# A change to a kernel

A Trainium2 kernel in Tile. Each change is traced through the code before it is run; then its result is given, and at the end why.

## The reference

~~~python
import jax, jax.numpy as jnp
from jax import lax
import numpy as np
D_MODEL = 1024
BATCH = 1
SEQ = 256
DEPTH = 2
MIX_WIDTH = D_MODEL
POOL_WIDTH = MIX_WIDTH // 2
POOL_WINDOWS = (2, 4, 8, 16)
N_POOL_GROUPS = len(POOL_WINDOWS)
POOL_GROUP = POOL_WIDTH // N_POOL_GROUPS
ATTN_WIDTH = MIX_WIDTH - POOL_WIDTH
HEAD_DIM = 64
N_HEADS = ATTN_WIDTH // HEAD_DIM
N_KV_HEADS = 2
GQA_GROUP = N_HEADS // N_KV_HEADS
WINDOW = 128
BLOCK = 128
Q_OFF = POOL_WIDTH
K_OFF = Q_OFF + N_HEADS * HEAD_DIM
V_OFF = K_OFF + N_KV_HEADS * HEAD_DIM
IN_WIDTH = V_OFF + N_KV_HEADS * HEAD_DIM
N_KEYS = 128
N_EXPERTS = N_KEYS * N_KEYS
PEER_HEADS = 8
PEER_TOPK = 16
D_KEY = 256
D_HALF = D_KEY // 2
PEER_CHUNK = 128
RMS_EPS = 1e-6
N_MOD = 6
kernel_name = "hybrid_pool_swa_peer_adaln_trunk"
def rms_norm(x, g):
    xf = x.astype(jnp.float32)
    y = xf * lax.rsqrt(jnp.mean(xf * xf, axis=-1, keepdims=True) + RMS_EPS)
    return (y * g.astype(jnp.float32)).astype(x.dtype)
def alibi_slopes(n_heads):
    return jnp.exp2(-8.0 * jnp.arange(1, n_heads + 1, dtype=jnp.float32) / n_heads)
def multiscale_pool(p, pool_w, pool_scale):
    B, S, _ = p.shape
    pg = p.reshape(B, S, N_POOL_GROUPS, POOL_GROUP)
    cs = jnp.cumsum(pg.astype(jnp.float32), axis=1)
    pos1 = jnp.arange(1, S + 1, dtype=jnp.float32)
    means = []
    for g, w in enumerate(POOL_WINDOWS):
        cg = cs[:, :, g]
        lag = jnp.pad(cg, ((0, 0), (w, 0), (0, 0)))[:, :S]
        means.append((cg - lag) / jnp.minimum(pos1, float(w))[None, :, None])
    pooled = jnp.stack(means, axis=2).astype(p.dtype) - pg
    mixed = jnp.einsum('bsgc,gcd->bsgd', pooled, pool_w)
    return mixed.reshape(B, S, POOL_WIDTH) * pool_scale
def band_blocks(t, nb):
    B = t.shape[0]
    tb = t.reshape(B, nb, BLOCK, N_KV_HEADS, HEAD_DIM)
    prev = jnp.pad(tb, ((0, 0), (1, 0), (0, 0), (0, 0), (0, 0)))[:, :nb]
    return jnp.concatenate([prev, tb], axis=2)
def sliding_window_attention(q, k, v, sinks):
    B, S = q.shape[:2]
    nb = S // BLOCK
    qb = q.reshape(B, nb, BLOCK, N_KV_HEADS, GQA_GROUP, HEAD_DIM)
    kb = band_blocks(k, nb)
    vb = band_blocks(v, nb)
    scores = jnp.einsum('bnqkgd,bnskd->bnkgqs', qb, kb,
                        preferred_element_type=jnp.float32) * (HEAD_DIM ** -0.5)
    qi = jnp.arange(BLOCK)[:, None]
    sj = jnp.arange(2 * BLOCK)[None, :]
    dist = qi + BLOCK - sj
    band_ok = (dist >= 0) & (dist < WINDOW)
    blk = jnp.arange(nb)[:, None, None]
    valid = band_ok[None] & ((blk > 0) | (sj[None] >= BLOCK))
    slopes = alibi_slopes(N_HEADS).reshape(N_KV_HEADS, GQA_GROUP)
    bias = -slopes[:, :, None, None] * dist.astype(jnp.float32)
    scores = jnp.where(valid[None, :, None, None], scores + bias[None, None], -jnp.inf)
    sink = sinks.astype(jnp.float32).reshape(N_KV_HEADS, GQA_GROUP)[None, None, :, :, None, None]
    sink = jnp.broadcast_to(sink, scores.shape[:-1] + (1,))
    probs = jax.nn.softmax(jnp.concatenate([scores, sink], axis=-1), axis=-1)[..., :-1]
    out = jnp.einsum('bnkgqs,bnskd->bnqkgd', probs.astype(v.dtype), vb)
    return out.reshape(B, S, N_HEADS * HEAD_DIM)
def peer_ffn(h, wq, subkeys, u, v):
    B, S, D = h.shape
    T = B * S
    hf = h.reshape(T, D)
    q = (hf @ wq).reshape(T, PEER_HEADS, 2, D_HALF)
    s = jnp.einsum('thpd,pnd->thpn', q, subkeys, preferred_element_type=jnp.float32)
    top_s, top_i = lax.top_k(s, PEER_TOPK)
    cand = top_s[:, :, 0, :, None] + top_s[:, :, 1, None, :]
    best_s, best_j = lax.top_k(cand.reshape(T, PEER_HEADS, PEER_TOPK * PEER_TOPK), PEER_TOPK)
    i1 = jnp.take_along_axis(top_i[:, :, 0], best_j // PEER_TOPK, axis=-1)
    i2 = jnp.take_along_axis(top_i[:, :, 1], best_j % PEER_TOPK, axis=-1)
    expert = (i1 * N_KEYS + i2).reshape(T, PEER_HEADS * PEER_TOPK)
    gate = jax.nn.softmax(best_s, axis=-1).reshape(T, PEER_HEADS * PEER_TOPK).astype(h.dtype)
    nc = T // PEER_CHUNK
    def expert_block(args):
        hc, ec, gc = args
        uc = jnp.take(u, ec, axis=0)
        a = jnp.einsum('cd,ced->ce', hc, uc)
        act = jax.nn.gelu(a, approximate=False) * gc
        vc = jnp.take(v, ec, axis=0)
        return jnp.einsum('ce,ced->cd', act, vc)
    out = lax.map(expert_block, (hf.reshape(nc, PEER_CHUNK, D),
                                 expert.reshape(nc, PEER_CHUNK, -1),
                                 gate.reshape(nc, PEER_CHUNK, -1)))
    return out.reshape(B, S, D)
def setup_inputs(seed: int = 0) -> dict:
    key = jax.random.key(seed)
    ks = jax.random.split(key, 20)
    f32 = jnp.float32
    nrm = lambda k, shape, s: jax.random.normal(k, shape, f32) * s
    return {
        "x": nrm(ks[0], (BATCH, SEQ, D_MODEL), 1.0),
        "c": nrm(ks[1], (BATCH, D_MODEL), 1.0),
        "w_ada": nrm(ks[2], (DEPTH, D_MODEL, N_MOD * D_MODEL), 0.5 * D_MODEL ** -0.5),
        "b_ada": nrm(ks[3], (DEPTH, N_MOD * D_MODEL), 0.02),
        "norm1_g": 1.0 + nrm(ks[4], (DEPTH, D_MODEL), 0.05),
        "norm2_g": 1.0 + nrm(ks[5], (DEPTH, D_MODEL), 0.05),
        "w_in": nrm(ks[6], (DEPTH, D_MODEL, IN_WIDTH), D_MODEL ** -0.5),
        "pool_w": nrm(ks[7], (DEPTH, N_POOL_GROUPS, POOL_GROUP, POOL_GROUP), POOL_GROUP ** -0.5),
        "pool_scale": 1.0 + nrm(ks[8], (DEPTH, POOL_WIDTH), 0.1),
        "q_norm_g": 1.0 + nrm(ks[9], (DEPTH, HEAD_DIM), 0.05),
        "k_norm_g": 1.0 + nrm(ks[10], (DEPTH, HEAD_DIM), 0.05),
        "attn_sinks": nrm(ks[11], (DEPTH, N_HEADS), 0.5),
        "mix_norm_g": 1.0 + nrm(ks[12], (DEPTH, MIX_WIDTH), 0.05),
        "w_out": nrm(ks[13], (DEPTH, MIX_WIDTH, D_MODEL), MIX_WIDTH ** -0.5),
        "peer_wq": nrm(ks[14], (DEPTH, D_MODEL, PEER_HEADS * D_KEY), D_MODEL ** -0.5),
        "peer_subkeys": nrm(ks[15], (DEPTH, 2, N_KEYS, D_HALF), D_HALF ** -0.5),
        "peer_u": nrm(ks[16], (DEPTH, N_EXPERTS, D_MODEL), D_MODEL ** -0.5),
        "peer_v": nrm(ks[17], (DEPTH, N_EXPERTS, D_MODEL), PEER_HEADS ** -0.5),
    }
def reference(x, c, w_ada, b_ada, norm1_g, norm2_g, w_in, pool_w, pool_scale, q_norm_g,
              k_norm_g, attn_sinks, mix_norm_g, w_out, peer_wq, peer_subkeys, peer_u, peer_v):
    B, S, D = x.shape
    cond = jax.nn.silu(c)
    for l in range(DEPTH):
        mod = (cond @ w_ada[l] + b_ada[l])[:, None, :]
        sh1, sc1, g1, sh2, sc2, g2 = jnp.split(mod, N_MOD, axis=-1)
        h = rms_norm(x, norm1_g[l]) * (1.0 + sc1) + sh1
        proj = h @ w_in[l]
        p = proj[..., :Q_OFF]
        q = proj[..., Q_OFF:K_OFF].reshape(B, S, N_HEADS, HEAD_DIM)
        k = proj[..., K_OFF:V_OFF].reshape(B, S, N_KV_HEADS, HEAD_DIM)
        v = proj[..., V_OFF:].reshape(B, S, N_KV_HEADS, HEAD_DIM)
        q = rms_norm(q, q_norm_g[l])
        k = rms_norm(k, k_norm_g[l])
        pool_out = multiscale_pool(p, pool_w[l], pool_scale[l])
        attn_out = sliding_window_attention(q, k, v, attn_sinks[l])
        y = jnp.concatenate([pool_out, attn_out], axis=-1).reshape(B, S, 2, MIX_WIDTH // 2)
        y = rms_norm(y, jnp.ones((MIX_WIDTH // 2,), jnp.float32)).reshape(B, S, MIX_WIDTH) * mix_norm_g[l]
        x = x + g1 * (y @ w_out[l])
        h2 = rms_norm(x, norm2_g[l]) * (1.0 + sc2) + sh2
        x = x + g2 * peer_ffn(h2, peer_wq[l], peer_subkeys[l], peer_u[l], peer_v[l])
    return x
_drawn_inputs = setup_inputs
def setup_inputs(seed=0):
    import zlib
    import numpy as np
    out = dict(_drawn_inputs(seed))
    spreads = {}
    factors = {'norm2_g': 3.08, 'q_norm_g': 5.081, 'k_norm_g': 5.027, 'attn_sinks': 8.0}
    for name, (base, spread) in spreads.items():
        noise = np.random.default_rng([zlib.crc32(name.encode()), seed]).standard_normal(out[name].shape)
        drawn = base * np.exp(spread * noise) if base else spread * noise
        out[name] = __import__('jax').numpy.asarray(drawn.astype(out[name].dtype))
    for name, factor in factors.items():
        out[name] = (out[name] * factor).astype(out[name].dtype)
    return out
~~~

## The kernel

This version passes the check below. Parts that the changes do not touch are left out, as marked.

~~~python
from contextlib import ExitStack
import concourse.bass as bass
import concourse.tile as tile
from concourse import mybir
from concourse._compat import with_exitstack
F32 = mybir.dt.float32
F16 = mybir.dt.float16
I32 = mybir.dt.int32
U16 = mybir.dt.uint16
AF = mybir.ActivationFunctionType
ALU = mybir.AluOpType
AX = mybir.AxisListType
L = 2
D = 1024
T = 256
P = 128
H = 8
EPS = 1e-6
WS = 256.0
VS = 16.0
GS = 16.0
NEG = -3.0e38
NTAIL = 5
NSC = 5
SMALL = 33
WP = 1
AP = 1
XAT = 3
TAT = 10
NCOL = 74
_INS = ["x", "cc", "adar", "win", "wout", "wq", "u", "v", "cols", "brow", "pw", "psc",
        "snk", "skt", "msk", "band", "cst", "iota", "ident16"]
class Arena:
    def __init__(self, ap, lo, hi):
        self.ap, self.at, self.hi = ap, lo, hi
    def f(self, n, dt=F32):
        w = n if dt in (F32, I32) else (n + 1) // 2
        w = (w + 7) // 8 * 8
        assert self.at + w <= self.hi, (self.at, w, self.hi)
        r = self.ap[:, self.at:self.at + w]
        self.at += w
        if dt != F32:
            r = r.bitcast(dt)
        return r[:, :n]
class Stream:
    def __init__(self, nc, items, raw, hl, ahead_dma, ahead_conv):
        self.nc, self.items, self.raw, self.hl = nc, items, raw, hl
        self.ad, self.ac = ahead_dma, ahead_conv
        self.nd = self.ncv = self.at = 0
        self.limit = len(items)
        self.dma_ins = []
        self.rt, self.ct = {}, {}
    def _dma(self, upto):
        while self.nd <= min(upto, len(self.items) - 1):
            if self.items[self.nd][3:]:
                t = self.hl.tile([P, 2048], F16, name="hlt", tag="hl").bitcast(F32)
            else:
                t = self.raw.tile([P, 1024], F32, name="rawt", tag="raw")
            self.dma_ins.append(self.nc.sync.dma_start(t, self.items[self.nd][0]).ins)
            self.rt[self.nd] = t
            self.nd += 1
    def split(self, r, scale, hi, lo, parts=1):
        w = 1024 // parts
        for c in range(0, 1024, w):
            c = slice(c, c + w)
            self.nc.scalar.activation(hi[:, c], r[:, c], AF.Copy, scale=scale)
            self.nc.vector.scalar_tensor_tensor(lo[:, c], in0=r[:, c], scalar=scale, in1=hi[:, c], op0=ALU.mult,
                                                op1=ALU.subtract)
    def _conv(self, upto):
        while self.ncv <= min(upto, self.limit, len(self.items) - 1):
            i = self.ncv
            self._dma(i)
            scale = self.items[i][1]
            if scale is not None:
                t = self.hl.tile([P, 2048], F16, name="hlt", tag="hl")
                hi, lo = t[:, :1024], t[:, 1024:]
                self.split(self.rt.pop(i), scale, hi, lo)
                self.ct[i] = (hi, lo)
            self.ncv += 1
    def get(self, kind):
        i = self.at
        assert self.items[i][2] == kind, (self.items[i][2], kind)
        self._dma(i + self.ad)
        self._conv(i + self.ac)
        self.at += 1
        return self.ct.pop(i) if self.items[i][1] is not None else self.rt.pop(i)
    def advance(self, ahead=None):
        self.limit = len(self.items)
        self._conv(self.at + (self.ac if ahead is None else ahead))
    def kind(self):
        return self.items[self.at][2] if self.at < len(self.items) else None
@with_exitstack
def trunk(ctx, tc, ins, out):
    nc = tc.nc
    act_e, dve, pe = nc.scalar, nc.vector, nc.tensor
    const = ctx.enter_context(tc.tile_pool(name="const", bufs=1))
    raw = ctx.enter_context(tc.tile_pool(name="raw", bufs=5))
    hl = ctx.enter_context(tc.tile_pool(name="hl", bufs=5))
    oh = ctx.enter_context(tc.tile_pool(name="oh", bufs=2))
    small = ctx.enter_context(tc.tile_pool(name="small", bufs=2))
    ps = ctx.enter_context(tc.tile_pool(name="ps", bufs=2, space=bass.MemoryType.PSUM))
    def pmm():
        return ps.tile([P, 512], F32, name="mm", tag="mm", bufs=2)
    def pacc():
        return ps.tile([P, 512], F32, name="acc", tag="acc", bufs=4)
    def pg():
        return ps.tile([P, 512], F32, name="g", tag="g", bufs=2)
    act = const.tile([P, P * T], F32, name="act")
    act3 = act.rearrange("p (i t) -> p i t", t=T)
    HALF = P * T // 2
    PRE = 10 * 1024
    FREE = PRE + 2560
    junk = act[:, PRE + 2048:PRE + 2304].bitcast(F16)
    x_sb = const.tile([P, 2, D], F32, name="x_sb")
    hbuf = const.tile([P, 2, 8, T], F16, name="hbuf")
    hhi, hlo = hbuf[:, 0], hbuf[:, 1]
    cst = const.tile([P, 256], F32, name="cst")
    ident, blk1 = cst[:, :128], cst[:, 128:256]
    id16 = const.tile([P, 128], F16, name="id16")
    iot = const.tile([P, 128, 2], F16, name="iot")
    iot16 = const.tile([P, 16], F16, name="iot16")
    ones = const.tile([P, 128], F32, name="ones")
    cols = const.tile([P, L, NCOL], F32, name="cols")
    cc = const.tile([P, 8], F32, name="cc")
    eps = const.tile([P, 1], F32, name="eps")
    cond = const.tile([P, 8], F32, name="cond")
    mod = const.tile([P, L, 4, 8], F32, name="mod")
    grow1 = const.tile([P, D], F32, name="grow1")
    acc_a = const.tile([P, D], F32, name="acc_a")
    pk = const.tile([P, 4, T], F16, name="pk")
    nc.sync.dma_start(cc, ins["cc"])
    nc.gpsimd.dma_start(cst, ins["cst"])
    nc.gpsimd.dma_start(cols, ins["cols"])
    nc.gpsimd.dma_start(id16, ins["ident16"])
    nc.gpsimd.dma_start(iot, ins["iota"])
    dve.memset(ones, 1.0)
    dve.memset(eps, EPS)
    def conv_items(a, n, s, kind):
        return [(a[j], s, kind) for j in range(n)]
    def spread(main, bg, lo, hi):
        o = list(main[:lo])
        n = hi - lo
        for i in range(n):
            o += bg[i * len(bg) // n:(i + 1) * len(bg) // n]
            o.append(main[lo + i])
        return o + list(main[hi:])
    SH1, SC1, G1, SH2, SC2, G2 = range(6)
    def ada_rows(l, c):
        return conv_items(ins["adar"][l, c], 8, None, ("row", l, c))
    items = []
    items += ada_rows(0, SC1) + ada_rows(0, SH1)
    items += conv_items(ins["win"][0], 10, None, "pre")
    vend = [0, 0]
    late = [t + (True,) for t in ada_rows(0, SC2)]
    items += conv_items(ins["wout"][0], 8, None, "pre")
    for n, t in enumerate(ada_rows(0, G1)):
        items += [t, late[n]] if n < NSC else [t]
    for n, t in enumerate(ada_rows(0, SH2)):
        items += [t, late[n]] if n >= NSC else [t]
    for l in range(L):
        if l == 1:
            items += conv_items(ins["wout"][1], 8, None, "pre")
        items += conv_items(ins["wq"][l], 16, WS, "w")
        uu = conv_items(ins["u"][l], 128, WS, "u")
        vv = conv_items(ins["v"][l], 128, VS, "v")
        if l == 0:
            uu = spread(uu, ada_rows(1, SC1) + ada_rows(1, SH1) + ada_rows(1, SC2), 8, 126)
            pre = conv_items(ins["win"][1], 10, None, "pre")
            vv = spread(vv, ada_rows(0, G2) + ada_rows(1, G1) + ada_rows(1, SH2) + pre, 66, 126)
        else:
            vv = spread(vv, ada_rows(1, G2), 66, 126)
        items += uu + vv
        vend[l] = len(items) - 1
    st = Stream(nc, items, raw, hl, 9, 3)
    st._dma(XAT)
    nc.sync.dma_start(x_sb, ins["x"])
    last = {}
    def rsqrt(out_ap, ss_ap, scale, n):
        v, t, y = (small.tile([P, 24], F32, name=nm, bufs=3)[:, :n] for nm in ("rs_v", "rs_t", "rs_y"))
        act_e.activation(y, ss_ap, AF.Ln, scale=scale, bias=eps)
        dve.tensor_scalar(v, ss_ap, scale, EPS, op0=ALU.mult, op1=ALU.add)
        last["act"] = act_e.activation(y, y, AF.Exp, scale=-0.5).ins
        dve.tensor_tensor(out=t, in0=y, in1=y, op=ALU.mult)
        dve.scalar_tensor_tensor(t, in0=t, scalar=-0.5, in1=v, op0=ALU.mult, op1=ALU.mult)
        dve.scalar_tensor_tensor(out_ap, in0=t, scalar=1.5, in1=y, op0=ALU.add, op1=ALU.mult)
    tabs = [act_e.activation(cond, cc, AF.Silu)]
    def load_exp_tables():
        with tc.issue_after(tabs[-1].ins):
            act_e.preload_act_table_set("natural_log_exp_and_others")
    SLOT = {SC1: 0, SH1: 1, SC2: 2, SH2: 3}
    GAIN = {SC1: 48, SC2: 56}
    def mod_finish(l, c, src, j0, n):
        o = mod[:, l, SLOT[c], j0:j0 + n]
        dve.tensor_tensor(out=o, in0=src, in1=cols[:, l, c * 8 + j0:c * 8 + j0 + n], op=ALU.add)
        if c in GAIN:
            dve.scalar_tensor_tensor(o, in0=o, scalar=1.0, in1=cols[:, l, GAIN[c] + j0:GAIN[c] + j0 + n],
                                     op0=ALU.add, op1=ALU.mult)
    ada_at = {}
    def ada_cols(l, c, acc, pt):
        for j in range(8):
            pe.matmul(pt[:, j:j + 1], lhsT=acc[:, j * 128:(j + 1) * 128], rhs=ones[:, 0:1], start=True,
                      stop=True)
        mod_finish(l, c, pt[:, 0:8], 0, 8)
    def ada_step(psum, dst=None, acc=None, pool=False, parts=1):
        acc = acc_a if acc is None else acc
        kind = st.kind()
        _, l, c = kind
        wt = st.get(kind)
        k = ada_at.get((l, c), 0)
        ada_at[(l, c)] = k + 1
        sc = cond[:, k:k + 1]
        row = c not in SLOT
        if k == 0 and row:
            nc.gpsimd.memset(acc, 0.0)
            nc.gpsimd.dma_start(acc[0:1, :], ins["brow"][l, 0 if c == G1 else 1])
        if pool:
            t = acc if k == 0 and not row else wt
            act_e.activation(t, wt, AF.Copy, scale=sc)
            if t is not acc:
                nc.gpsimd.tensor_tensor(out=acc, in0=acc, in1=t, op=ALU.add)
        elif k == 0 and not row:
            dve.tensor_scalar_mul(acc, wt, sc)
        else:
            for o in range(0, 1024, 1024 // parts):
                o = slice(o, o + 1024 // parts)
                last["ada"] = dve.scalar_tensor_tensor(acc[:, o], in0=wt[:, o], scalar=sc, in1=acc[:, o],
                                                       op0=ALU.mult, op1=ALU.add).ins
        if k < 7:
            return
        if not row:
            if psum is not None:
                ada_cols(l, c, acc, psum())
            return
        g = dst[c]
        for h in range(2):
            pt = psum()
            s = slice(h * 512, (h + 1) * 512)
            pe.matmul(pt, lhsT=ones, rhs=acc[:, s], start=True, stop=True)
            act_e.activation(g[:, s], pt, AF.Copy, scale=GROW[c])
    GROW = {G1: 1.0 / WS, G2: 1.0 / (VS * GS)}
    def mm_u(pt, w, hi, lo):
        wh, wl = (a.rearrange("p (k c) -> p k c", k=8) for a in w)
        n = 0
        for k in range(8):
            for a, b in ((wh, hi), (wh, lo), (wl, hi)):
                pe.matmul(pt, lhsT=a[:, k], rhs=b[:, k], start=n == 0, stop=n == 23)
                n += 1
    def mm_v(acc, w, ahi, alo, first, end):
        wh, wl = w
        for n, (a, b) in enumerate(((ahi, wh), (ahi, wl), (alo, wh))):
            for h in range(2):
                last["mm"] = pe.matmul(acc[h], lhsT=a, rhs=b[:, h * 512:(h + 1) * 512], start=first and n == 0,
                                       stop=end and n == 2).ins
    def residual(acc, grow, tmp, tt):
        for h in range(2):
            s = slice(h * 512, (h + 1) * 512)
            dve.tensor_tensor(out=tmp[h], in0=acc[h], in1=grow[:, s], op=ALU.mult)
            dve.tensor_tensor(out=x_sb[:, tt, s], in0=x_sb[:, tt, s], in1=tmp[h], op=ALU.add)
    def diag(tt, r):
        dg = act[:, PRE + 2304 + tt * 128:PRE + 2304 + tt * 128 + 128]
        last["dve"] = dve.tensor_scalar_mul(dg, ident, r).ins
        return dg
    def transposes(pts, src, r, ks, tt):
        dg = diag(tt, r)
        for n, k in enumerate(ks):
            o = (n % 2) * 256 + tt * 128
            pe.matmul(pts[n // 2][:, o:o + 128], lhsT=src[:, tt, k * 128:(k + 1) * 128], rhs=dg, start=True,
                      stop=True)
    class Norm:
        def __init__(self):
            self.pts = [[pmm(), pg()] for _ in range(2)]
            self.second = None
        def factors(self, tt):
            ss, s2, r = (small.tile([P, n], F32, name=nm) for n, nm in ((2, "n_ss"), (1, "n_s2"), (1, "n_r")))
            for h in range(2):
                act_e.activation(junk, x_sb[:, tt, h * 512:(h + 1) * 512], AF.Square,
                                 accum_out=ss[:, h:h + 1])
            dve.tensor_tensor(out=s2, in0=ss[:, 0:1], in1=ss[:, 1:2], op=ALU.add)
            rsqrt(r, s2, 1.0 / D, 1)
            return r
        def turn(self, tt, r):
            dg = diag(tt, r)
            for k in range(8):
                pe.matmul(self.pts[tt][k // 4][:, k % 4 * 128:k % 4 * 128 + 128],
                          lhsT=x_sb[:, tt, k * 128:(k + 1) * 128], rhs=dg, start=True, stop=True)
        def begin(self, product, accs, grow, tmp, extra=None):
            product(0)
            residual(accs[0], grow, tmp, 0)
            r = self.factors(0)
            product(1)
            self.banks = [pacc(), pacc()]
            with tc.issue_after(last["mm"]):
                self.turn(0, r)
                if extra is not None:
                    extra(self.banks[0])
            self.second = lambda: residual(accs[1], grow, tmp, 1)
        def affine(self, tts, hf, gcol, scol):
            ts = slice(tts[0] * 128, tts[-1] * 128 + 128)
            w = 128 * len(tts)
            for kp in range(4):
                f = hf[kp % 2][:, 2 * ts.start:2 * ts.stop]
                for kk in range(2):
                    k = kp * 2 + kk
                    for n, tt in enumerate(tts):
                        act_e.activation(f[:, kk * w + n * 128:kk * w + n * 128 + 128],
                                         self.pts[tt][k // 4][:, k % 4 * 128:k % 4 * 128 + 128],
                                         AF.Identity, scale=gcol[:, k:k + 1], bias=scol[:, k:k + 1])
                f3 = f.rearrange("p (k t) -> p k t", k=2)
                dve.tensor_copy(hhi[:, kp * 2:kp * 2 + 2, ts], f3)
                last["h"] = dve.tensor_tensor(out=hlo[:, kp * 2:kp * 2 + 2, ts], in0=f3,
                                              in1=hhi[:, kp * 2:kp * 2 + 2, ts], op=ALU.subtract).ins
        def products(self, ws, q, tts):
            o = q * 256
            ts = slice(tts[0] * 128, tts[-1] * 128 + 128)
            for k in range(8):
                for pt, w in zip(self.banks, ws[2 * q:2 * q + 2]):
                    wh, wl = (a.rearrange("p (k c) -> p k c", k=8) for a in w)
                    for n, (a, b) in enumerate(((wh, hhi), (wh, hlo), (wl, hhi))):
                        pe.matmul(pt[:, o + ts.start:o + ts.stop], lhsT=a[:, k], rhs=b[:, k, ts],
                                  start=k + n == 0, stop=k == 7 and n == 2)
        def finish(self, hf, gcol, scol, ws):
            if self.second is None:
                self.affine((0, 1), hf, gcol, scol)
                for q in range(2):
                    self.products(ws, q, (0, 1))
            else:
                self.second()
                self.affine((0,), hf, gcol, scol)
                self.products(ws, 0, (0,))
                self.turn(1, self.factors(1))
                self.products(ws, 1, (0,))
                self.affine((1,), hf, gcol, scol)
                for q in range(2):
                    self.products(ws, q, (1,))
            return [self.banks[c % 2][:, c // 2 * 256:c // 2 * 256 + 256] for c in range(4)]
    pre = []
    def take_pre(n, slot, parts=1):
        for o in range(slot, slot + n):
            h2 = act[:, o * 1024:o * 1024 + 1024].bitcast(F16)
            pre.append((h2[:, :1024], h2[:, 1024:]))
            st.split(st.get("pre"), WS, *pre[-1], parts)
    def mixer(l, norm):
        a = Arena(act, FREE, P * T)
        tmp = [act[:, PRE + 1024 + h * 512:PRE + 1536 + h * 512] for h in range(2)]
        msk = a.f(H * 256).rearrange("p (h s) -> p h s", h=H)
        pw = a.f(512)
        psc = a.f(512)
        snk = a.f(8)
        band = a.f(4 * 3 * 128).rearrange("p (g b t) -> p g b t", g=4, b=3)
        nsnk = a.f(8)
        def small_loads():
            nc.sync.dma_start(pw, ins["pw"][l])
            nc.sync.dma_start(snk, ins["snk"][l])
            nc.sync.dma_start(msk, ins["msk"])
            nc.sync.dma_start(band, ins["band"])
            nc.sync.dma_start(psc, ins["psc"][l])
            dve.tensor_scalar_mul(nsnk, snk, -1.0)
        gk = a.f(1)
        sq = a.f(5 * T).rearrange("p (c t) -> p c t", c=5)
        kraw, kT, vT, vt = a.f(T), a.f(T), a.f(T), a.f(T)
        qT = a.f(4 * T).rearrange("p (c t) -> p c t", c=4)
        A = a.f(256).rearrange("p (t k d) -> p t k d", t=2, k=2)
        rqk = a.f(20)
        y = a.f(2 * D).rearrange("p (t d) -> p t d", t=2)
        PT = [sq[:, 0:4].rearrange("p c t -> p (c t)").rearrange("p (j q) -> p j q", q=128),
              a.f(16 * 128).rearrange("p (j q) -> p j q", q=128)]
        S = [a.f(H * (128 + 128 * n)).rearrange("p (h s) -> p h s", h=H) for n in range(2)]
        mx = [a.f(8) for _ in range(2)]
        den = [a.f(8) for _ in range(2)]
        esk = [a.f(8) for _ in range(2)]
        pT = a.f(4 * T).rearrange("p (g t) -> p g t", g=4)
        z = [a.f(512) for _ in range(2)]
        yss = [a.f(2) for _ in range(2)]
        junk2 = a.f(512, F16)
        hf = [a.f(512) for _ in range(2)]
        if l == 0:
            norm = Norm()
            rs = [norm.factors(tt) for tt in range(2)]
            for n in range(TAT):
                ada_step(None, None, acc_a if n < 8 else grow1)
            with tc.issue_after(last["ada"]):
                ada_cols(0, SC1, acc_a, pacc())
                for tt in range(2):
                    norm.turn(tt, rs[tt])
            for _ in range(16 - TAT):
                ada_step(None, None, grow1)
            take_pre(2, 0)
            ada_cols(0, SH1, grow1, pacc())
            norm.banks = [pacc(), pacc()]
            st._dma(SMALL)
            with tc.issue_after(st.dma_ins[SMALL]):
                small_loads()
        else:
            small_loads()
        if l == 0:
            with tc.issue_after(last["ada"]):
                take_pre(2, 2)
        first = norm.finish(hf, mod[:, l, 0], mod[:, l, 1], [pre.pop(0) for _ in range(4)])
        with tc.issue_after(last["dve"]):
            dve.tensor_tensor(out=gk, in0=cols[:, l, 72:73], in1=cols[:, l, 73:74], op=ALU.mult)
            dve.tensor_scalar_mul(gk, gk, 0.125 / WS)
            if l == 0:
                dve.tensor_copy(iot16, iot[:, 0:16, 0])
        if l == 0:
            take_pre(6, 4)
        else:
            st.limit = st.at + 7
        take_pre(4, 0, WP)
        def tile():
            return pre.pop(0)
        def chunk(name):
            pt = pmm()[:, :T]
            mm_u(pt, tile(), hhi, hlo)
            return pt
        qss = pg()
        def sums(c):
            for tt in range(2):
                pe.matmul(qss[:, tt * 10 + c * 2:tt * 10 + c * 2 + 2], lhsT=sq[:, c, tt * 128:tt * 128 + 128],
                          rhs=blk1[:, 0:128:64], start=True, stop=True)
        pt, ptv = first[:2]
        act_e.activation(sq[:, 0], pt, AF.Square, scale=1.0 / WS)
        act_e.activation(kraw, pt, AF.Copy, scale=gk)
        act_e.activation(vT, ptv, AF.Copy, scale=1.0 / WS)
        sums(0)
        for c in range(4):
            pt = first[2 + c] if c < 2 else chunk(f"q{c}")
            act_e.activation(sq[:, 1 + c], pt, AF.Square, scale=1.0 / WS)
            dve.tensor_scalar_mul(qT[:, c], pt, 1.0 / WS)
            if c:
                sums(c)
        pp = {0: chunk("p0")}
        sums(4)
        rsqrt(rqk, qss[:, 0:20], 1.0 / 64, 20)
        dve.tensor_copy(A, rqk.rearrange("p (t c) -> p t c", t=2)[:, :, 0:2].unsqueeze(3).to_broadcast(
            [P, 2, 2, 64]))
        pt = pg()
        for tt in range(2):
            pe.matmul(pt[:, tt * 128:tt * 128 + 128], lhsT=A[:, tt].rearrange("p k d -> p (k d)"), rhs=ident,
                      start=True, stop=True)
        dve.tensor_tensor(out=kT, in0=kraw, in1=pt[:, :T], op=ALU.mult)
        pt = pg()
        for tt in range(2):
            pe.transpose(pt[:, tt * 128:tt * 128 + 128], vT[:, tt * 128:tt * 128 + 128], ident)
        act_e.copy(vt, pt[:, :T])
        def scores(n):
            w = 128 + 128 * n
            for hp in range(4):
                pt = pacc()
                for hh in range(2):
                    h = hp * 2 + hh
                    j, c = h // 4, h % 4
                    rows = slice(j * 64, j * 64 + 64)
                    pe.matmul(pt[:, hh * 256:hh * 256 + w], lhsT=qT[rows, c, n * 128:n * 128 + 128],
                              rhs=kT[rows, 0:w], start=True, stop=True)
                for hh in range(2):
                    h = hp * 2 + hh
                    i = n * 10 + (1 + h % 4) * 2 + h // 4
                    dve.scalar_tensor_tensor(S[n][:, h], in0=pt[:, hh * 256:hh * 256 + w],
                                             scalar=rqk[:, i:i + 1], in1=msk[:, h, 256 - w:256],
                                             op0=ALU.mult, op1=ALU.add)
                if hp % 2:
                    hs = slice(hp * 2 - 2, hp * 2 + 2)
                    dve.tensor_reduce(out=mx[n][:, hs], in_=S[n][:, hs], axis=AX.X, op=ALU.max)
                    dve.scalar_tensor_tensor(mx[n][:, hs], in0=mx[n][:, hs], scalar=-1.0, in1=nsnk[:, hs],
                                             op0=ALU.mult, op1=ALU.min)
                    for h in range(hp * 2 - 2, hp * 2 + 2):
                        act_e.activation(S[n][:, h], S[n][:, h], AF.Exp, bias=mx[n][:, h:h + 1],
                                         accum_out=den[n][:, h:h + 1])
            dve.tensor_tensor(out=esk[n], in0=snk, in1=mx[n], op=ALU.add)
            act_e.activation(esk[n], esk[n], AF.Exp)
            dve.tensor_tensor(out=den[n], in0=den[n], in1=esk[n], op=ALU.add)
            dve.reciprocal(den[n], den[n])
        def apply(n):
            m = 1 + n
            for q4 in range(2 * m):
                pt = pg()
                for e in range(4):
                    jj = q4 * 4 + e
                    h, s = jj // m, jj % m
                    pe.transpose(pt[:, e * 128:e * 128 + 128], S[n][:, h, s * 128:s * 128 + 128], ident)
                dst = PT[n][:, q4 * 4:q4 * 4 + 4].rearrange("p j q -> p (j q)")
                if q4 == 1:
                    act_e.copy(dst, pt)
                else:
                    dve.tensor_copy(dst, pt)
            o = pg()
            for h in range(H):
                j = h // 4
                for s in range(m):
                    pe.matmul(o[:, h * 64:h * 64 + 64], lhsT=PT[n][:, h * m + s],
                              rhs=vt[:, s * 128 + j * 64:s * 128 + j * 64 + 64], start=s == 0,
                              stop=s == m - 1)
            dve.tensor_tensor(out=y[:, n, 512:1024].rearrange("p (h d) -> p h d", h=H),
                              in0=o.rearrange("p (h d) -> p h d", h=H),
                              in1=den[n].unsqueeze(2).to_broadcast([P, H, 64]), op=ALU.mult)
            act_e.activation(junk, y[:, n, 512:1024], AF.Square, accum_out=yss[1][:, n:n + 1])
        def pool_chunk(g):
            pt = pp[g] if g in pp else chunk(f"p{g}")
            act_e.activation(pT[:, g], pt, AF.Copy, scale=1.0 / WS)
        scores(0)
        pool_chunk(0)
        pool_chunk(1)
        scores(1)
        pool_chunk(2)
        apply(0)
        pool_chunk(3)
        def y_half(h):
            pts = [pmm(), pg()]
            ks = range(4 * h, 4 * h + 4)
            for tt in range(2):
                r = small.tile([P, 1], F32, name="y_r")
                rsqrt(r, yss[h][:, tt:tt + 1], 1.0 / 512, 1)
                transposes(pts, y, r, ks, tt)
            for n in range(2):
                f = hf[n]
                for kk in range(2):
                    k = 4 * h + 2 * n + kk
                    act_e.activation(f[:, kk * 256:(kk + 1) * 256], pts[n][:, kk * 256:(kk + 1) * 256], AF.Copy,
                                     scale=cols[:, l, 64 + k:65 + k])
                f3 = f.rearrange("p (k t) -> p k t", t=T)
                ks = slice(4 * h + 2 * n, 4 * h + 2 * n + 2)
                dve.tensor_copy(hhi[:, ks], f3)
                last["y"] = dve.tensor_tensor(out=hlo[:, ks], in0=f3, in1=hhi[:, ks], op=ALU.subtract).ins
        apply(1)
        with tc.high_priority():
            for tt in range(2):
                pt = pacc()
                for g in range(4):
                    pe.matmul(pt[:, g * 128:g * 128 + 128], lhsT=pT[:, g, tt * 128:tt * 128 + 128],
                              rhs=pw[:, g * 128:g * 128 + 128], start=True, stop=True)
                if tt:
                    act_e.copy(z[tt], pt)
                else:
                    dve.tensor_copy(z[tt], pt)
            for tt in range(2):
                pt = pacc()
                for g in range(4):
                    gs = slice(g * 128, g * 128 + 128)
                    if tt == 0:
                        pe.matmul(pt[:, gs], lhsT=band[:, g, 0], rhs=z[0][:, gs], start=True, stop=True)
                    else:
                        pe.matmul(pt[:, gs], lhsT=band[:, g, 1], rhs=z[0][:, gs], start=True, stop=False)
                        pe.matmul(pt[:, gs], lhsT=band[:, g, 2], rhs=z[1][:, gs], start=False, stop=True)
                dve.tensor_tensor(out=y[:, tt, 0:512], in0=pt, in1=psc, op=ALU.mult)
                act_e.activation(junk2, y[:, tt, 0:512], AF.Square, accum_out=yss[0][:, tt:tt + 1])
            y_half(0)
        y_half(1)
        take_pre(4, 4, WP)
        if l == 0:
            acch = act[:, PRE:PRE + 1024]
            while isinstance(st.kind(), tuple):
                if st.kind()[2] == G1:
                    ada_step(pmm, {G1: grow1}, grow1, True)
                elif st.kind()[2] == SH2:
                    with tc.issue_after(last["y"]):
                        ada_step(None, None, acch, False, AP)
                else:
                    ada_step(None, None, None, False, AP)
        accs = [[pacc() for _ in range(2)] for _ in range(2)]
        tok = [slice(0, 128), slice(128, 256)]
        for k in range(4):
            w = pre.pop(0)
            for tt in range(2):
                mm_v(accs[tt], w, hhi[:, k, tok[tt]], hlo[:, k, tok[tt]], k == 0, False)
        ws = [pre.pop(0) for _ in range(4)]
        st.advance(4)
        def rest(tt):
            for k in range(4, 8):
                mm_v(accs[tt], ws[k - 4], hhi[:, k, tok[tt]], hlo[:, k, tok[tt]], False, k == 7)
        def extra(pt):
            ada_cols(0, SH2, acch, pt[:, 0:8])
            ada_cols(0, SC2, acc_a, pt[:, 8:16])
        norm = Norm()
        norm.begin(rest, accs, grow1, tmp, extra if l == 0 else None)
        st.limit = st.at + 4
        first = norm.finish(hf, mod[:, l, 2], mod[:, l, 3], [st.get("w") for _ in range(4)])
        st.advance()
        return first
    def peer(l, first):
        a = Arena(act, HALF, P * T)
        skt = a.f(256).rearrange("p (s n) -> p s n", s=2)
        nc.gpsimd.dma_start(skt, ins["skt"][l])
        sc = [a.f(16 * 128).rearrange("p (j n) -> p j n", j=16) for _ in range(2)]
        qj = [a.f(T) for _ in range(3)]
        tmp = [a.f(128) for _ in range(2)]
        V = [a.f(256).rearrange("p (j r) -> p j r", j=16) for _ in range(2)]
        I = [a.f(256, U16).rearrange("p (j r) -> p j r", j=16) for _ in range(2)]
        def top16(vals, idx, src, t):
            dve.max(vals[:, 0:8], src)
            dve.max_index(idx[:, 0:8], vals[:, 0:8], src)
            dve.match_replace(out=t, in_to_replace=vals[:, 0:8], in_values=src, imm_value=NEG)
            dve.max(vals[:, 8:16], t)
            dve.max_index(idx[:, 8:16], vals[:, 8:16], t)
        def picks():
            If = [a.f(256, F16).rearrange("p (j r) -> p j r", j=16) for _ in range(2)]
            cand = a.f(8 * 112).rearrange("p (h m) -> p h m", h=8)
            B = a.f(256).rearrange("p (h r) -> p h r", h=16)
            J = a.f(256, U16).rearrange("p (h r) -> p h r", h=16)
# ... lines 599 to 673 left out
        NPICK = 32 + 2 * 9 + 4 + 2 * 7
        def gates():
            for r in range(2):
                for t0 in range(0, T, 8):
                    pv = [pk[:, q, t0:t0 + 8].rearrange("p (c t) -> p c t", t=2).unsqueeze(2)
                          for q in range(4)]
                    lt = oh.tile([P, 4, 128, 2], F16, name="lt")
                    rt = oh.tile([P, 4, 64, 2], F16, name="rt", bufs=1)
                    rh = oh.tile([P, 4, 64, 2], F16, name="rh")
                    rl = oh.tile([P, 4, 64, 2], F16, name="rl")
# ... lines 684 to 705 left out
        def key_scores(j):
            nonlocal sps
            if j % 4 == 0:
                sps = [pacc(), pacc()]
            for tt in range(2):
                pe.matmul(sps[tt][:, (j % 4) * 128:(j % 4) * 128 + 128],
                          lhsT=qs[j][:, tt * 128:tt * 128 + 128], rhs=skt[:, j % 2], start=True, stop=True)
            if j % 4 == 3:
                for tt in range(2):
                    act_e.copy(sc[tt][:, j - 3:j + 1].rearrange("p j n -> p (j n)"), sps[tt])
# ... lines 716 to 763 left out
            def mm(tt, i=i, w=w, ahi=ahi, alo=alo):
                s = slice(i % 2 * T + tt * 128, i % 2 * T + tt * 128 + 128)
                mm_v(accs[tt], w, ahi[:, s], alo[:, s], i == 0, i == 127)
# ... lines 767 to 774 left out
        def rest(tt):
            for mm in tail:
                mm(tt)
# ... lines 778 to 782 left out
        for tt in range(2):
# ... lines 784 to 788 left out
    norm = None
    load_exp_tables()
    for l in range(L):
        norm = peer(l, mixer(l, norm))
    assert st.kind() is None
def layout(inputs):
# ... lines 795 to 797 left out
    def u_like(w):
        n = w.shape[2] // 128
        return c(w.reshape(L, 8, 128, n, 128).transpose(0, 3, 2, 1, 4).reshape(L, n, 128, 1024))
    def colform(b):
        return b.reshape(L, -1, 128).transpose(2, 0, 1)
# ... lines 803 to 816 left out
    r["cols"] = c(np.concatenate(
        [colform(f["b_ada"]), colform(f["norm1_g"]), colform(f["norm2_g"]), colform(f["mix_norm_g"]),
         colform(np.tile(f["q_norm_g"], (1, 2))), colform(np.tile(f["k_norm_g"], (1, 2)))], axis=2))
# ... lines 820 to 835 left out
        win = 2 << g
# ... lines 837 to 842 left out
def kernel(**inputs):
# ... lines 844 to 849 left out
    for name in _INS:
        a = laid[name]
        arrays[f"in_{name}_dram"] = a
        args[name] = nc.dram_tensor(f"in_{name}_dram", a.shape, mybir.dt.from_np(a.dtype),
                                    kind="ExternalInput").ap()
    out = nc.dram_tensor("out_0_dram", (T, D), F32, kind="ExternalOutput").ap()
# ... lines 856 to 860 left out
~~~

## The check

Each version is built for the chip and then run in the instruction-level simulator with its race detector on. The run must end, and the outputs must be finite and agree with the reference within bounds. A version can fail by a data race, a semaphore race, a deadlock, NaN or inf, wrong values, a read of memory that it has not written, or a refusal by the build. The simulator fills memory that was never written with NaN and refuses most reads of bytes that still belong to an earlier tile. Tile gives a tile its slot at its first write; tiles of one tag take their slots in the order in which the code first writes them, while other ready work may be reordered; a deadlock over slots is found when the kernel is built.

## Change 1, to the kernel above

~~~diff
--- before.py
+++ after.py
@@ -148,8 +148,8 @@
     def ada_rows(l, c):
         return conv_items(ins["adar"][l, c], 8, None, ("row", l, c))
     items = []
-    items += ada_rows(0, SC1) + ada_rows(0, SH1)
-    items += conv_items(ins["win"][0], 10, None, "pre")
+    win = conv_items(ins["win"][0], 10, None, "pre")
+    items += ada_rows(0, SC1) + win[:4] + ada_rows(0, SH1) + win[4:]
     vend = [0, 0]
     late = [t + (True,) for t in ada_rows(0, SC2)]
     items += conv_items(ins["wout"][0], 8, None, "pre")
@@ -304,7 +304,8 @@
                     for n, tt in enumerate(tts):
                         act_e.activation(f[:, kk * w + n * 128:kk * w + n * 128 + 128],
                                          self.pts[tt][k // 4][:, k % 4 * 128:k % 4 * 128 + 128],
-                                         AF.Identity, scale=gcol[:, k:k + 1], bias=scol[:, k:k + 1])
+                                         AF.Identity, scale=gcol[:, k:k + 1],
+                                         bias=0.0 if scol is None else scol[:, k:k + 1])
                 f3 = f.rearrange("p (k t) -> p k t", k=2)
                 dve.tensor_copy(hhi[:, kp * 2:kp * 2 + 2, ts], f3)
                 last["h"] = dve.tensor_tensor(out=hlo[:, kp * 2:kp * 2 + 2, ts], in0=f3,
@@ -355,7 +356,8 @@
             nc.sync.dma_start(band, ins["band"])
             nc.sync.dma_start(psc, ins["psc"][l])
             dve.tensor_scalar_mul(nsnk, snk, -1.0)
-        gk = a.f(1)
+        gk, sbk, sb = a.f(1), a.f(1), a.f(10)
+        shi, slo = a.f(8, F16), a.f(8, F16)
         sq = a.f(5 * T).rearrange("p (c t) -> p c t", c=5)
         kraw, kT, vT, vt = a.f(T), a.f(T), a.f(T), a.f(T)
         qT = a.f(4 * T).rearrange("p (c t) -> p c t", c=4)
@@ -376,26 +378,27 @@
         if l == 0:
             norm = Norm()
             rs = [norm.factors(tt) for tt in range(2)]
-            for n in range(TAT):
-                ada_step(None, None, acc_a if n < 8 else grow1)
-            with tc.issue_after(last["ada"]):
-                ada_cols(0, SC1, acc_a, pacc())
-                for tt in range(2):
-                    norm.turn(tt, rs[tt])
-            for _ in range(16 - TAT):
-                ada_step(None, None, grow1)
-            take_pre(2, 0)
-            ada_cols(0, SH1, grow1, pacc())
+            for n in range(8):
+                ada_step(None, None, acc_a)
+                if n == XAT:
+                    for tt in range(2):
+                        norm.turn(tt, rs[tt])
+            ada_cols(0, SC1, acc_a, pacc())
+            take_pre(4, 0)
             norm.banks = [pacc(), pacc()]
             st._dma(SMALL)
             with tc.issue_after(st.dma_ins[SMALL]):
                 small_loads()
         else:
             small_loads()
+        w4 = [pre.pop(0) for _ in range(4)]
+        first = norm.finish(hf, mod[:, l, 0], mod[:, l, 1] if l else None, w4)
         if l == 0:
-            with tc.issue_after(last["ada"]):
-                take_pre(2, 2)
-        first = norm.finish(hf, mod[:, l, 0], mod[:, l, 1], [pre.pop(0) for _ in range(4)])
+            for _ in range(8):
+                ada_step(None, None, grow1)
+            ada_cols(0, SH1, grow1, pacc())
+            dve.tensor_copy(shi, mod[:, l, 1])
+            dve.tensor_tensor(out=slo, in0=mod[:, l, 1], in1=shi, op=ALU.subtract)
         with tc.issue_after(last["dve"]):
             dve.tensor_tensor(out=gk, in0=cols[:, l, 72:73], in1=cols[:, l, 73:74], op=ALU.mult)
             dve.tensor_scalar_mul(gk, gk, 0.125 / WS)
@@ -408,27 +411,46 @@
         take_pre(4, 0, WP)
         def tile():
             return pre.pop(0)
-        def chunk(name):
+        def shift(c, w):
+            if l:
+                return
+            pt = pacc()
+            for i, (wh, wl) in enumerate(w):
+                n = 0
+                for k in range(8):
+                    ks = slice(k * 128, k * 128 + 128)
+                    for a_, b_ in ((wh, shi), (wh, slo), (wl, shi)):
+                        pe.matmul(pt[:, i:i + 1], lhsT=a_[:, ks], rhs=b_[:, k:k + 1], start=n == 0, stop=n == 23)
+                        n += 1
+            dve.tensor_scalar_mul(sb[:, c:c + len(w)], pt[:, 0:len(w)], 1.0 / WS)
+            if c == 0:
+                dve.tensor_tensor(out=sbk, in0=pt[:, 0:1], in1=gk, op=ALU.mult)
+        def bias(c):
+            return 0.0 if l else sb[:, c:c + 1]
+        def chunk(c):
             pt = pmm()[:, :T]
-            mm_u(pt, tile(), hhi, hlo)
+            w = tile()
+            mm_u(pt, w, hhi, hlo)
+            shift(c, [w])
             return pt
         qss = pg()
+        shift(0, w4)
         def sums(c):
             for tt in range(2):
                 pe.matmul(qss[:, tt * 10 + c * 2:tt * 10 + c * 2 + 2], lhsT=sq[:, c, tt * 128:tt * 128 + 128],
                           rhs=blk1[:, 0:128:64], start=True, stop=True)
         pt, ptv = first[:2]
-        act_e.activation(sq[:, 0], pt, AF.Square, scale=1.0 / WS)
-        act_e.activation(kraw, pt, AF.Copy, scale=gk)
-        act_e.activation(vT, ptv, AF.Copy, scale=1.0 / WS)
+        act_e.activation(sq[:, 0], pt, AF.Square, scale=1.0 / WS, bias=bias(0))
+        act_e.activation(kraw, pt, AF.Identity, scale=gk, bias=0.0 if l else sbk)
+        act_e.activation(vT, ptv, AF.Identity, scale=1.0 / WS, bias=bias(1))
         sums(0)
         for c in range(4):
-            pt = first[2 + c] if c < 2 else chunk(f"q{c}")
-            act_e.activation(sq[:, 1 + c], pt, AF.Square, scale=1.0 / WS)
-            dve.tensor_scalar_mul(qT[:, c], pt, 1.0 / WS)
+            pt = first[2 + c] if c < 2 else chunk(2 + c)
+            act_e.activation(sq[:, 1 + c], pt, AF.Square, scale=1.0 / WS, bias=bias(2 + c))
+            dve.tensor_scalar(qT[:, c], pt, 1.0 / WS, bias(2 + c), op0=ALU.mult, op1=ALU.add)
             if c:
                 sums(c)
-        pp = {0: chunk("p0")}
+        pp = {0: chunk(6)}
         sums(4)
         rsqrt(rqk, qss[:, 0:20], 1.0 / 64, 20)
         dve.tensor_copy(A, rqk.rearrange("p (t c) -> p t c", t=2)[:, :, 0:2].unsqueeze(3).to_broadcast(
@@ -495,8 +517,8 @@
                               in1=den[n].unsqueeze(2).to_broadcast([P, H, 64]), op=ALU.mult)
             act_e.activation(junk, y[:, n, 512:1024], AF.Square, accum_out=yss[1][:, n:n + 1])
         def pool_chunk(g):
-            pt = pp[g] if g in pp else chunk(f"p{g}")
-            act_e.activation(pT[:, g], pt, AF.Copy, scale=1.0 / WS)
+            pt = pp[g] if g in pp else chunk(6 + g)
+            act_e.activation(pT[:, g], pt, AF.Identity, scale=1.0 / WS, bias=bias(6 + g))
         scores(0)
         pool_chunk(0)
         pool_chunk(1)
~~~

### Trace

1. The hunks in order.
- Stream order: SC1 rows become items 0-7, `win[:4]` 8-11, SH1 rows 12-19, `win[4:]` 20-25. All use tag "raw", 5 slots.
- `affine`: bias 0.0 when `scol` is None.
- Arena: new `sbk`, `sb`, `shi`, `slo`.
- Layer 0 prologue: `norm.turn` moves inside the SC1 loop; `take_pre(4, 0)` precedes `norm.banks`; the SH1 rows and `ada_cols(0, SH1, grow1, pacc())` move after `norm.finish`. Touches tags "acc", "raw", "mm", "g".
- `shift`, `bias`, `chunk`: one new "acc" tile per call in layer 0, writing `sb`, `sbk`. Copy becomes Identity with a bias; `qT` uses `tensor_scalar`.
- `chunk(6)` and `pool_chunk`: a bias `sb[:, 6+g]` and further "acc" tiles.

2. Do the stream kinds still match? Eight `ada_step` calls take items 0-7. `take_pre(4, 0)` takes 8-11 ("pre"). Eight `ada_step` calls take 12-19. `take_pre(6, 4)` takes 20-25, and `take_pre(4, 0, WP)` takes 26-29, the first `wout` items. The item count before index 26 is 8+4+8+6 = 26, as before (16+10), so `SMALL = 33` names the same item. The asserts in `get` hold.

3. Do the "raw" slots cycle? `st._dma(SMALL)` traces DMAs up to item 33 before `norm.finish`. If the items are released in order, item n needs the slot of item n-5. Items 12-19 are read by DVE `scalar_tensor_tensor` into `grow1`, which depends only on the DMA and `cond`. Items 20-25 are read by `split` into act slots 4-9, with no earlier reader in layer 0. Items 26-29 go to act slots 0-3, which hold `w4`, and must follow the readers of `w4`: `products` and now `shift(0, w4)`. Items 31-33 need the slots of 26-28, and `small_loads` sits behind item 33 on the sync queue. `shift(0, w4)` needs `shi`, `slo`, `gk` and an "acc" slot, none of which comes from `small_loads`. The chain ends if the "acc" slot is free, tested next.

4. "acc" tiles (bufs=4) in layer 0, in first-write order:
- A: `ada_cols(0, SC1, acc_a, pacc())`, released after `mod_finish` reads `pt[:, 0:8]`.
- B0, B1: `norm.banks`, first written in `products`.
- C: `ada_cols(0, SH1, ...)`, released after its `mod_finish`.
- D: `shift(0, w4)`, the fifth tile.
B0 is read through `first[0]` and `first[2]`, B1 through `first[1]` and `first[3]`. Those readers now need `sb`, which comes from D. Does D wait for a slot held by B0 or B1? Slots held: B0 and B1, two of four. A is released before `affine` can finish, since `affine` reads `mod[:, 0, 0]` written from A. C is released independently of D. D gets a slot, and the suspected cycle does not form.

5. Later "acc" tiles. `chunk(4)` (loop c=2) takes E, `chunk(5)` F, `chunk(6)` G. Each is released after one `tensor_scalar_mul` into `sb`, with no dependence on later tiles. `scores(0)` takes four; their readers need `rqk` (from `sums(4)`, from `sb[:, 5]`, tile F, earlier) and `msk` (step 3). `pool_chunk(1)` calls `chunk(7)`, whose shift tile follows those four; then `scores(1)`, `chunk(8)`, `chunk(9)`. Every reader depends only on tiles written earlier, so each slot wait ends.

6. "mm" and "g" (bufs=2 each). `Norm()` holds both slots of each tag from `turn` until `affine` reads them; `affine` needs A only. `qss = pg()` is first written in `sums(0)`, after `affine`. `chunk(4)` and `chunk(5)` take two "mm" slots, read by the activation and `tensor_scalar` that need E and F. `pp[0]` holds one slot until `pool_chunk(0)`, whose bias comes from G. `chunk(7)` takes the other slot. No "mm" tile waits on a reader traced after its own first write in a cycle.

7. Moved `norm.turn` at n == 3. It reads `rs[tt]`, written in `factors`, and `diag` writes `dg` in act before the matmuls read it. `last["dve"]` is set by `diag`, so `tc.issue_after(last["dve"])` for `gk` has its entry. The removed blocks were `issue_after(last["ada"])` edges, NoSync ordering only; the data edges remain with Tile.

8. PSUM accumulation in `shift`. For i = 0, 24 matmuls write column 0, start at n == 0, stop at 23. For i = 1 the start matmul targets column 1 of the same bank. Does it damage column 0? The Trainium skill, "PSUM — Partial Sum Buffer", states that the first flag clears the bank's written-bits but not data, and that matmuls complete in program order. Its warning concerns a group still open; group 0 has ended before group 1 starts, and column 0 is only read afterwards. i = 3 ends at column 3, and `pt[:, 0:4]` is fully written. For `chunk`, only column 0 is written and `pt[:, 0:1]` read.

9. Values. The reference has h = norm·(1+sc1) + sh1, so proj = h0@W + sh1@W. `mm_u` uses `a[:, k]` of the view "p (k c)", the same bytes as `a_[:, ks]`. `mod[:, l, 1]` is SH1 in column form [128, 8], the layout that served as bias for k in `affine`. The product is WS·(W^T sh1), one value per output feature on the partition, matching the chunk's partitions. `sb` = that/WS, added after scale 1/WS: correct for `sq`, `vT`, `qT`, `pT`. `kraw` = pt·gk + sbk with sbk = pt_shift·gk, which equals (pt + pt_shift)·gk. Indices: `first[c]` pairs `ws[c]` (bank c%2, half c//2), and `sb[:, i]` pairs `w4[i]`; chunks 4-9 pop `pre` in order, giving `sb[:, 4..9]` within 10 columns. The hi/lo split keeps three terms, as elsewhere.

10. Writers before readers. `shi`, `slo`: written right after `ada_cols(0, SH1)`, read in `shift`. `gk`: written before `shift(0, w4)` is traced. `shift(0, w4)` reads act slots 0-3, but `take_pre(4, 0, WP)` is traced before it. Step 3 assumed the reverse order and is corrected here. The trace order is `first = norm.finish(...)`, `take_pre(6, 4)`, `take_pre(4, 0, WP)`, then `qss = pg()`, `shift(0, w4)`. `take_pre` writes `act[:, o*1024:o*1024+1024]` for o = 0..3, the same bytes as `w4`, with items 26-29: `wout` rows 0-3. Tile tracks dependencies in trace order, so `shift(0, w4)` reads after those writes, and it multiplies sh1 by `wout` blocks instead of `win` chunks 0-3.

11. Consequence. `sb[:, 0:4]` and `sbk` are finite, of similar size to the right values (sh1 about 0.3, unit-variance weights), but unrelated to them. K, V and the first two Q chunks get wrong biases in layer 0; V is off by a sizeable fraction, and the logits carry gains near 5×5. The bytes are written and belong to the one `act` tile, and the access is ordered, so no race or stale read arises. The reversed order adds no cycle: splits 26-29 wait only for `products`. Chunks 4-9 read slots 4-9 before `take_pre(4, 4, WP)` and are right.

12. Operands. Each DVE instruction has one PSUM input; fp16 matmul operands are in SBUF; Arena growth is 40 words. An immediate 0.0 bias on Identity: the Trainium skill, "ScalarE: Activation LUTs", allows immediates. Layer 1 skips `shift`. `peer` and `layout` are partly left out and are not relied on.

13. Weighing. No deadlock, race or illegal operand follows from the printed lines. The overwritten `w4` is certain on every schedule. The forecast is a run that ends with finite outputs outside the bounds.

Verdict before the run: it gives wrong values (chance of passing: 4 in 100).

### Result

The version gave wrong values.

~~~text
output 0 (1, 256, 1024): relative error 2.644e-01 (under 2e-2 is asked for); farthest at (0, 163, 450): 3.687657356262207 for 0.9226258993148804
~~~

## Trying a fix

Step 10 of the trace found this fault: `shift(0, w4)` follows `take_pre(4, 0, WP)` on the same slots. Output 0's relative error 2.644e-01, farthest 3.6877 for 0.9226, fits those wrong `sb[:, 0:4]` and `sbk`. The refill must come after the shift's reads.

~~~diff
--- before.py
+++ after.py
@@ -409,5 +409,4 @@
         else:
             st.limit = st.at + 7
-        take_pre(4, 0, WP)
         def tile():
             return pre.pop(0)
@@ -436,4 +435,5 @@
         qss = pg()
         shift(0, w4)
+        take_pre(4, 0, WP)
         def sums(c):
             for tt in range(2):
~~~

The shift now reads `win` blocks before the `wout` splits overwrite slots 0-3, and `pre` keeps its order because `chunk(4)` pops later. Layer 1 keeps its trace. The new risk is a cycle: items 31-33 now wait for the shift through the splits of 26-28, but the shift needs only rows 12-19, `gk` and the fifth "acc" tile, whose slot is free. The remaining risk is a second value fault hidden so far, which looks small. Chance of passing: 92 in 100.

The patched version passed the check.

The run confirms that with the refill after the shift the values are within bounds and no slot cycle forms; the patched version was not run on a chip. The patch cures the fault and keeps the change. It gives up an overlap: the splits of items 26-29 now also wait for the shift's matmuls. Moving the shift above the refill would serve too. "needs only rows 12-19, `gk`" is short: the shift also reads `w4`, items 8-11.

## Why change 1 failed

The deciding rule comes from the code: `w4` and the refill alias the same bytes of one `act` tile, and conflicting accesses to the same bytes are ordered as traced, so a view yields whatever was written last before the read. In the original kernel's layer 0, once the splits had filled those slots, the only readers before the refill were the `products` matmuls in `norm.finish`, and no reader of the old contents came after it. By the code a chip would compute the same wrong product (not run).

The trace in hindsight. Step 10 decided it. Step 3 was false in saying that items 26-29 "must follow the readers of `w4`: `products` and now `shift(0, w4)`"; in the failing version they follow `products` only, as step 10 corrected. In the patched version they follow both, and its run shows that the chain of step 3 ends in that order too. Step 3 was also inexact about the SH1 rows: item 12 is read by `dve.tensor_scalar_mul(acc, wt, sc)`, and only items 13-19 by `scalar_tensor_tensor`; this changes nothing in the verdict. The counts hold: 8+4+8+6 = 26 items, and Arena growth of 8+16+8+8 = 40 words. Step 9's pairing of `w4[i]` with `first[i]` used printed lines; which `win` chunk is K, V or Q rests on the left-out `layout`. That the failing version ran to its end settles the slot doubts of steps 3-6 and the immediate bias of step 12; the patched version confirms steps 8 and 9 in the simulator only. Two wordings were false without touching the verdict: step 11's "unit-variance weights" (`w_in` and `w_out` are drawn with standard deviation 1/32, which keeps the product at the size of sh1) and step 12's "Each DVE instruction has one PSUM input" (at most one; `dve.tensor_copy(shi, mod[:, l, 1])` has none).

To carry over. When a change adds a later reader of a view into a hand-reused region of one tile (here `w4` in `act`), list every write to those offsets traced between the fill and the new read; an ordered overwrite raises no race and may show only as wrong values, as here.
